# A change to a kernel

A Trainium2 kernel in raw Bass. Each change is traced through the code before it is run; then its result is given, and at the end why.

## The inputs

From the reference program:

~~~python
D_MODEL = 1024
BATCH = 1
SEQ = 1024
DEPTH = 2
GRID_W = 64
HEAD_DIM = 64
N_BRANCH = 4
BRANCH_W = 256
Q_BLOCK = 128
ROPE_THETA = 10000.0
EPS = 1e-6
NEG_INF = -1e30
MLA_HEADS = 4
MLA_Q_LORA = 256
MLA_KV_LORA = 128
MLA_NOPE = 64
MLA_ROPE = 32
MLA_V = 64
GQA_HEADS = 4
GQA_KV_HEADS = 2
DIL_PATTERNS = ((128, 1), (512, 4), (2048, 16))
DIL_GROUPS = 3
DIL_HEADS = 4
WIN_HEADS = 4
WIN_KV_HEADS = 2
WIN_HALF = 128
WIN_BLOCK = 128
T5_BUCKETS = 32
T5_MAX_DIST = 1024
T5_HEADS = DIL_GROUPS * DIL_HEADS + WIN_HEADS
IN_WIDTHS = (
    MLA_Q_LORA, MLA_KV_LORA, MLA_ROPE,
    GQA_HEADS * HEAD_DIM, GQA_KV_HEADS * HEAD_DIM, GQA_KV_HEADS * HEAD_DIM,
    DIL_GROUPS * DIL_HEADS * HEAD_DIM, DIL_GROUPS * DIL_HEADS * HEAD_DIM, DIL_GROUPS * DIL_HEADS * HEAD_DIM,
    WIN_HEADS * HEAD_DIM, WIN_KV_HEADS * HEAD_DIM, WIN_KV_HEADS * HEAD_DIM,
    N_BRANCH * BRANCH_W,
    N_BRANCH * D_MODEL,
)
IN_WIDTH = sum(IN_WIDTHS)
_drawn_inputs = setup_inputs
def setup_inputs(seed: int = 0) -> dict:
    key = jax.random.key(seed)
    ks = jax.random.split(key, 16)
    f32 = jnp.float32
    def nrm(k, shape, scale):
        return jax.random.normal(k, shape, f32) * scale
    def gain(k, shape):
        return 1.0 + 0.05 * jax.random.normal(k, shape, f32)
    return {
        "x": nrm(ks[0], (BATCH, SEQ, D_MODEL), 1.0),
        "norm_g": gain(ks[1], (DEPTH, D_MODEL)),
        "w_in": nrm(ks[2], (DEPTH, D_MODEL, IN_WIDTH), D_MODEL ** -0.5),
        "mla_q_norm_g": gain(ks[3], (DEPTH, MLA_Q_LORA)),
        "mla_kv_norm_g": gain(ks[4], (DEPTH, MLA_KV_LORA)),
        "w_mla_q_up": nrm(ks[5], (DEPTH, MLA_Q_LORA, MLA_HEADS * (MLA_NOPE + MLA_ROPE)), MLA_Q_LORA ** -0.5),
        "w_mla_kv_up": nrm(ks[6], (DEPTH, MLA_KV_LORA, MLA_HEADS * (MLA_NOPE + MLA_V)), MLA_KV_LORA ** -0.5),
        "gqa_q_norm_g": gain(ks[7], (DEPTH, HEAD_DIM)),
        "gqa_k_norm_g": gain(ks[8], (DEPTH, HEAD_DIM)),
        "win_sink": nrm(ks[9], (DEPTH, WIN_HEADS), 0.5),
        "t5_table": nrm(ks[10], (T5_BUCKETS, T5_HEADS), 0.2),
        "w_branch": nrm(ks[11], (DEPTH, N_BRANCH, BRANCH_W, D_MODEL), BRANCH_W ** -0.5),
        "w_out": nrm(ks[12], (DEPTH, D_MODEL, D_MODEL), D_MODEL ** -0.5),
        "final_norm_g": gain(ks[13], (D_MODEL,)),
    }
def setup_inputs(seed=0):
    import zlib
    import numpy as np
    out = dict(_drawn_inputs(seed))
    spreads = {}
    factors = {'norm_g': 6.371,
     'mla_q_norm_g': 8.0,
     'mla_kv_norm_g': 8.0,
     'gqa_q_norm_g': 8.0,
     'gqa_k_norm_g': 8.0,
     'win_sink': 8.0,
     't5_table': 4.069}
    for name, (base, spread) in spreads.items():
        noise = np.random.default_rng([zlib.crc32(name.encode()), seed]).standard_normal(out[name].shape)
        drawn = base * np.exp(spread * noise) if base else spread * noise
        out[name] = jnp.asarray(drawn.astype(out[name].dtype))
    for name, factor in factors.items():
        out[name] = (out[name] * factor).astype(out[name].dtype)
    return out
~~~

## The kernel

This version passes the check below. Parts that the changes do not touch are left out, as marked.

~~~python
from contextlib import ExitStack
import numpy as np
import concourse.bass as bass
from concourse import mybir
F32 = mybir.dt.float32
F32R = mybir.dt.float32r
ALU = mybir.AluOpType
ACT = mybir.ActivationFunctionType
AX = mybir.AxisListType
P = 128
S = 1024
D = 1024
DEPTH = 2
ST = S // P
KC = D // P
HALF = 512
NB = 4
BW = 256
BC = BW // P
HD = 64
HEADS = 4
EPS = 1e-6
# ... lines 23 to 25 left out
A_Q, A_KV, A_KR = 256, 128, 32
A_W = A_Q + A_KV + A_KR
# ... lines 28 to 58 left out
    for kind, ((half, dilation), stride) in enumerate(zip(PATTERNS + ((WIN, 1),), STRIDES + (1,))):
# ... lines 60 to 85 left out
    def settle(self):
        self.eng.wait_ge(self.sem, self.n)
def build(nc, x, norm_g, w_in, q_norm_g, kv_norm_g, w_q_up, w_kv_up, gqa_q_g, gqa_k_g, win_sink,
          t5_table, w_branch, w_out, final_g, c_onehot, c_mask, c_rope_a, c_rope_b, c_ident,
          out):
    with ExitStack() as ctx:
        def sb(name, shape, dt=F32):
            return ctx.enter_context(nc.sbuf_tensor(name, shape, dt))
# ... lines 94 to 103 left out
        xh = sb("xh", [P, KC, S], F32R)
        xl = sb("xl", [P, KC, S], F32R)
# ... lines 106 to 108 left out
        acc_m = acc[:, :].rearrange("p (k s) -> p k s", k=KC)
        ak_high, ak_rest = (acc_split[:, o:o + 4 * S].rearrange("p (h s) -> p h s", h=HEADS) for o in (0, 4 * S))
        rows_split = lent("rows_split", [P, 12 * P])
# ... lines 112 to 116 left out
        yh = sb("yh", [P, BC, S], F32R)
        toep_rows = lent("toep_rows", [HEADS, 4, TOEP], F32)
        yl = sb("yl", [P, BC, S], F32R)
# ... lines 120 to 126 left out
        gs_split = lent("gs_split", [P, BC, S])
        gs = sb("gs", [P, BC, S])
# ... lines 129 to 133 left out
        araw = att[:, 4096 - ST * A_W:].rearrange("p (t c) -> p t c", t=ST)
# ... lines 135 to 139 left out
        pt_split = lent("pt_split", [P, 2 * HALF])
# ... lines 141 to 146 left out
        bk_stack = sb("bk_stack", [P, 2, 2, S], F32R)
# ... lines 148 to 158 left out
        A_RING = 4
# ... lines 160 to 170 left out
        halfpow = sb("halfpow", [P, 64])
        stat = sb("stat", [P, 64])
        var = sb("var", [P, 64])
        rstd = sb("rstd", [P, 64])
        cst = sb("cst", [P, 4, 2, REC])
        U_MAX = 32
        mx = sb("mx", [P, U_MAX])
        nm = sb("nm", [P, U_MAX])
        ssum = sb("ssum", [P, U_MAX])
# ... lines 180 to 187 stand in the diff
        prob_flat = prob[:, :, :].rearrange("p b n -> p (b n)")
        pt_flat = ptsb[:, :, :].rearrange("p b n -> p (b n)")
        onehot = gs[0:T5_BUCKETS, :, :].rearrange("b c s -> b (c s)").rearrange("b (k o) -> b k o", k=4)
# ... lines 191 to 209 left out
        pair_out = pt_flat[:, 0:4 * P].rearrange("p (b n) -> p b n", b=2)
        xg = att[:, 0:2 * S].rearrange("p (b k t) -> p b k t", b=2, k=KC)
# ... lines 212 to 217 stand in the diff
        consts_in = sem("consts_in")
        ident_in = sem("ident_in")
# ... lines 220 to 238 left out
        var_set = each_layer("var_set")
        rstd_set = each_layer("rstd_set")
# ... lines 241 to 243 left out
        xh_set = each_layer("xh_set")
        xl_set = each_layer("xl_set")
# ... lines 246 to 251 left out
        silu_done = each_layer("silu_done")
        t_ready = each_layer("t_ready")
        t_freed_dve = each_layer("t_freed_dve")
# ... lines 255 to 257 left out
        cq_set = each_layer("cq_set")
# ... lines 259 to 265 left out
        lg_ready = each_layer("lg_ready")
# ... lines 267 to 275 left out
        yn_set = each_layer("yn_set")
# ... lines 277 to 280 left out
        yh_set = each_layer("yh_set")
        yl_set = each_layer("yl_set")
        mg_ready = each_layer("mg_ready")
        sig_set = each_layer("sig_set")
        mg_done = each_layer("mg_done")
        gates_done = each_layer("gates_done")
        gates_ahead = each_layer("gates_ahead")
# ... lines 288 to 290 left out
        dve_chain = sem("dve_chain")
# ... lines 292 to 299 left out
        tiles = []
# ... lines 301 to 303 left out
        tgroups = []
# ... lines 305 to 309 left out
        def wait_tbank(eng, g, l):
            if g >= 2:
                who, n = tgroups[g - 2]
                eng.wait_ge((t_freed_dve if who == "dve" else t_freed_act)[l], n)
        units = []
# ... lines 315 to 334 left out
        branches = []
        for n in range(NB):
# ... lines 337 to 365 left out
            elif n == 2:
                for g, r in enumerate(STRIDES):
                    L = S // r
# ... lines 369 to 446 left out
        def plan_units(u0, u1, y_by_tile, passes=()):
# ... lines 448 to 550 left out
        def freed(l, f):
            signal, count = fill_freed_at[f]
            return signal[l], count
# ... lines 554 to 558 left out
        def inc(ins, signal, n=1):
            ins.then_inc(signal, n)
# ... lines 561 to 680 left out
                    for t in p["tiles"]:
# ... lines 682 to 714 left out
        def _(pe):
# ... lines 716 to 721 left out
            for l in range(DEPTH):
# ... lines 723 to 730 left out
                def by_channel(dst, t, half, ks=range(KC), act=None):
                    toks = slice(half * HALF, (half + 1) * HALF)
                    ah, al = act or (xh, xl)
# ... lines 734 to 737 left out
                def window_tokens(w, r):
                    c, k0, m = w
                    lo = c + r * k0
                    return vT[:, lo:lo + r * (m - 1) + 1:r]
                def wait_fill(f):
                    if fill_bank[f] in fill_bank[:f]:
                        before = f - 1 - fill_bank[:f][::-1].index(fill_bank[f])
                        pe.wait_ge(*freed(l, before))
# ... lines 746 to 748 left out
                def one_product(dst, t, half, m, ks=range(KC), act=None):
                    i, form = divmod(m, 3)
                    k = ks[i]
                    toks = slice(half * HALF, (half + 1) * HALF)
                    w = (wh, wh, wl)[form][:, t % 2, k, :]
                    ah, al = act or (xh, xl)
# ... lines 755 to 766 left out
                def value_transposes(p, v):
                    g, idx, rows = p["v_groups"][v]
                    if v == 0:
                        pe.wait_ge(*freed(l, p["fill"] + (5 if "g" in p else 7)))
# ... lines 771 to 776 left out
                def wait_operands(p):
                    if "g" not in p:
                        pe.wait_ge(t_freed_act[l], tgroups[p["v_groups"][-1][0]][1])
                    pe.wait_ge(*freed(l, p["fill"] + (3 if "g" in p else 5)))
                    pe.wait_ge(stack_twice[l], 4 * fill_copy[p["fill"] + 1][2])
                    if p is branches[2]["passes"][0]:
                        pe.wait_ge(*freed(l, p["fill"] + 5))
                def merge_part(m0, m1):
                    mms = 3 * WSLOT
                    for m in range(m0, m1):
                        h, i = divmod(m, mms)
                        t = branches[2]["merge_tiles"][h // 2]
                        count = 4 * KC + h
                        if i == 0:
                            pe.wait_ge(w_split[l], t + 1)
                            if h:
                                pe.wait_ge(sig_set[l], count)
                        if i == FILL_MMS and h:
                            pe.wait_ge(mg_done[l], count)
                        if i < FILL_MMS:
                            one_product(ps[:, 2, :], t, h % 2, i)
                        else:
                            ins = one_product(ps[:, 3, :], t, h % 2, i - FILL_MMS, range(KC, WSLOT), (yh, yl))
                            if i == mms - 1:
                                inc(ins, mg_ready[l])
                def tok_step(t, kk, st, bank, w):
# ... lines 803 to 809 stand in the diff
                        pe.matmul(dst, ah, bl, start=False, stop=False, skip_group_check=True)
                        ins = pe.matmul(dst, al, bh, start=False, stop=last, skip_group_check=True)
                    return ins
                def tok_product(tt, w, enter, ready, banks=range(ST), ahead=0, kks_ahead=2):
# ... lines 814 to 831 left out
                def tok_ahead(st):
                    if l:
                        pe.wait_ge(out_added[l - 1], ST + 4 + st + 1)
                    pe.wait_ge(xl_set[l], st + 1)
                    for kk in range(2):
                        pe.wait_ge(w_split[l], tok_a[kk] + 1)
# ... lines 838 to 871 left out
                def values(s, u0):
# ... lines 873 to 878 left out
                    for g, chunks in u["groups"]:
                        who, count = tgroups[g]
                        pe.wait_ge(t_freed_dve[l] if who == "dve" else t_freed_act[l], count)
# ... lines 882 to 899 left out
                def dense_attention(b):
                    u0, u1 = b["span"]
                    y = iter(b["y"])
                    for s, begun, paired, tiles_of in dense_steps(b):
                        for st in tiles_of(s - 6):
# ... lines 905 to 910 stand in the diff
                        if paired(s - 4):
                            pair = (s - 4) // 2
                            pe.wait_ge(pair_emptied[l], pair + 1)
                            for e, v in enumerate(pair_units(pair)):
# ... lines 915 to 918 left out
                        if paired(s - 3):
# ... lines 920 to 922 left out
                            pe.wait_ge(t_freed_dve[l], tgroups[u["groups"][-1][0]][1])
# ... lines 924 to 946 left out
                def enter_a(kk, st):
                    if kk == 0:
                        pe.wait_ge(xl_set[l], st + 1)
                tok_product(tok_a, A_W, enter_a, tok_ready[l], A_BANKS, AHEAD)
                merged = 0
                for b in branches:
# ... lines 953 to 958 left out
                    for i, t in enumerate(b["gate_tiles"] if n == 1 else []):
                        pe.wait_ge(w_split[l], t + 1)
                        for half in range(2):
                            pe.wait_ge(mg_done[l], merged - 3 + 2 * i + half)
                            fill(f + 2 * i + half, t, half)
                    if n == 3:
                        def dilated_y(half):
                            pe.wait_ge(yn_set[l], half + 1)
                            for st in range(half * 4, half * 4 + 4):
                                y_transposes(branches[2]["y"][st], yc[:, half, st % 4, :])
                        for j, t in enumerate(p["tiles"]):
# ... lines 970 to 978 left out
                    for j, t in enumerate(p["tiles"]):
# ... lines 980 to 982 left out
                        for half in range(2):
                            if n == 2 and j < 2:
                                pe.wait_ge(mg_done[l], merged - 3 + 2 * j + half)
                            fill(f + 2 * j + half, t, half)
                    if n == 3:
                        for i, t in enumerate(b["gate_tiles"]):
                            pe.wait_ge(w_split[l], t + 1)
                            for half in range(2):
                                fill(b["gate_fill"] + 2 * i + half, t, half)
# ... lines 992 to 998 stand in the diff
                            fills_part(b["gate_fill"], b["gate_tiles"], PREP_PART * s, PREP_PART * (s + 1))
                            if s < ST:
                                g = b["prep"]["cq", s]
                                pe.wait_ge(cq_set[l], s + 1)
# ... lines 1003 to 1007 left out
                            if 0 <= s - 1 < ST:
                                i = s - 1
                                pe.wait_ge(t_freed_dve[l], tgroups[b["prep"]["cq", i]][1])
# ... lines 1011 to 1030 left out
                    if n < 2:
                        if n == 0:
# ... lines 1033 to 1039 stand in the diff
                            pe.wait_ge(yl_set[l], 2 * 3)
                    if n < 2:
                        dense_attention(b)
                    y = iter(b["y"])
                    ring = units[u0]["ring"]
                    lt, lv, ly = lags(u0)
                    keys_tile = branches[3]["passes"][0]["tiles"][:1]
                    if n >= 2:
                        for s in range(u0, u1 + ly):
                            k, i = divmod(s - u0, 16)
                            if s < u1:
                                if n == 2 and k and i == 0:
                                    wait_operands(b["passes"][k])
# ... lines 1053 to 1058 stand in the diff
                                values(s - lv, u0)
                            if u0 <= s - lt < u1:
# ... lines 1061 to 1068 left out
                                    fills_part(b["gate_fill"], b["gate_tiles"] + keys_tile, GATE_PART * i, GATE_PART * (i + 1))
                            if n == 2 and s >= u1:
                                m = GATE_PART * 16 + TAIL_PART * (s - u1)
                                fills_part(b["gate_fill"], b["gate_tiles"] + keys_tile, m, m + TAIL_PART)
# ... lines 1073 to 1087 left out
                    if n == 3:
                        pe.wait_ge(mg_done[l], merged)
                    pe.wait_ge(exp_done[l], b["passes"][-1]["units"][1])
                    last_y = b["y"][-1]
                    pe.wait_ge(t_freed_dve[l], tgroups[last_y][1])
# ... lines 1093 to 1097 left out
                    for i, t in enumerate(b["merge_tiles"]):
                        pe.wait_ge(w_split[l], t + 1)
                        for half in range(2):
                            if merged % 16 >= 4:
                                pe.wait_ge(mg_done[l], merged - 3)
# ... lines 1103 to 1106 left out
                            if i == 0:
                                pe.wait_ge(yl_set[l], 2 * n + half + 1)
                            if merged % 16 >= 2:
                                pe.wait_ge(mg_done[l], merged - 1)
# ... lines 1111 to 1121 left out
                def enter_out(kk, st):
                    if kk == 0 and st not in (4, 5):
                        pe.wait_ge(mg_done[l], merged + (st - 3 if st < 4 else st - 7))
                    if st == 0:
                        pe.wait_ge(xl_set[l], ST + 2 * kk + 2)
                tok_product(out_tiles[:4], HALF, enter_out, out_ready[l])
                for st in range(ST):
                    bank = 4 + st % 4
                    pe.wait_ge(out_added[l], bank + 1 if st < 4 else ST + st - 3)
                    toks = slice(st * P, (st + 1) * P)
                    for kk in range(4):
# ... lines 1133 to 1139 stand in the diff
                            ins = pe.matmul(ps[:, bank, :], al, bh, start=False, stop=kk == 3 and k == 1)
                    inc(ins, out_ready[l])
# ... lines 1142 to 1144 left out
        def _(act):
# ... lines 1146 to 1162 left out
            chain = Chain(act, act_chain)
            rows_normed(0)
            for l in range(DEPTH):
# ... lines 1166 to 1208 left out
                def empty_fill(p, j, n):
# ... lines 1210 to 1213 left out
                    bank = ps[:, fill_bank[f], :]
# ... lines 1215 to 1218 left out
                    for e in range(2):
                        own = slice(e * HD, (e + 1) * HD)
                        high = stack_at(p, kind, j, e)[0]
                        inc(act.activation(place(high[own, :]), seen(bank[own, :]), ACT.Copy,
                                           scale=-SCALE if kind == "q" else 1.0), stack_high[l])
                def empty_values(p, v, n):
                    g, idx, rows = p["v_groups"][v]
# ... lines 1226 to 1233 stand in the diff
                def silu_sigmoid(b, j):
                    f = b["gate_fill"] + j
                    c, half = divmod(j, 2)
                    if b["n"] == 3:
                        act.wait_ge(yl_set[l], 2 * 2 + half + 1)
                    act.wait_ge(fill_ready[l], f + 1)
                    inc(act.activation(gs[:, c, half * HALF:(half + 1) * HALF], ps[:, fill_bank[f], :],
# ... lines 1241 to 1250 stand in the diff
                for b in branches:
                    n = b["n"]
                    if n in (1, 2):
                        act.wait_ge(mg_done[l], merged)
                    if n == 1:
                        for j in range(2 * BC):
                            silu_sigmoid(b, j)
                    p = b["passes"][0]
                    if n == 2:
                        for j in range(2 * len(p["tiles"])):
                            empty_fill(p, j, n)
                    if n == 3:
                        split_high(2)
                        for j in (6, 7):
                            empty_fill(p, j, n)
                        for j in range(2):
# ... lines 1267 to 1271 left out
                    if n == 0:
                        for s in range(1, ST + 4):
# ... lines 1274 to 1289 left out
                            if 0 <= s - 3 < ST:
# ... lines 1291 to 1294 left out
                                toks = slice(i * P, (i + 1) * P)
# ... lines 1296 to 1303 left out
                    lt, lv, ly = lags(u0)
                    if n < 2:
# ... lines 1306 to 1310 left out
                        for s, begun, paired, _ in dense_steps(b):
# ... lines 1312 to 1315 left out
                            if paired(s - 3):
                                pair = (s - 3) // 2
                                act.wait_ge(pair_ready[l], pair + 1)
                                if pair >= 2:
                                    act.wait_ge(pv_done[l], 2 * pair - 2)
# ... lines 1321 to 1349 left out
                                for j in range(2 * len(after["tiles"])):
                                    if i == emptied_in(j):
                                        empty_fill(after, j, n)
                    if n == 2:
                        act.wait_ge(lg_ready[l], u1)
                        for j in range(2):
                            empty_fill(branches[3]["passes"][0], j, 3)
                        for half in range(2):
                            act.wait_ge(dil_diff[l], half + 1)
                            inc(act.activation(d_exp, d_arg, ACT.Exp), dil_exp[l])
                            act.wait_ge(yn_set[l], 1)
                            for j in range(2 + 2 * half, 4 + 2 * half):
                                empty_fill(branches[3]["passes"][0], j, 3)
# ... lines 1363 to 1381 stand in the diff
                            for g, high in zip(branches[1]["prep"][st], (bq_stack, bk_stack[:, :, 0, :])):
                                act.wait_ge(t_ready[l], g + 1)
                                c = high.shape[1]
# ... lines 1385 to 1391 stand in the diff
        def _(dve):
            dve.memset(halfpow[:, :], -0.5).then_inc(halfpow_set, 1)
            dve.wait_ge(consts_in, 16 * 3)
            dve.tensor_scalar(table, table, -1.0, None, ALU.mult).then_inc(table_negated, 1)
            dve.wait_ge(toep_made, 4)
            dve.tensor_tensor(toep_rows[:, :, :], ps[0:HEADS, 0:4, :], maskrow[:, :, :], ALU.add).then_inc(toep_masked, 1)
            dve.wait_ge(ident_in, 16)
            dve.tensor_tensor(fold[:, :], ident[:, 0:HD], ident[:, HD:2 * HD], ALU.add).then_inc(fold_set, 1)
            def row_gains(m, st):
# ... lines 1401 to 1403 left out
                if st >= 2:
                    dve.wait_ge(xh_set[m], st - 1)
                    dve.wait_ge(xl_set[m], st - 1)
# ... lines 1407 to 1413 left out
            def row_rests(m, st):
                toks = slice(st * P, (st + 1) * P)
                dve.wait_ge(xh_set[m], st + 1)
# ... lines 1417 to 1426 left out
            chain = Chain(dve, dve_chain)
# ... lines 1428 to 1434 left out
            for l in range(DEPTH):
                def step(ins):
                    chain.add(ins)
                    chain.settle()
# ... lines 1439 to 1450 stand in the diff
                    if u["who"] == "act":
# ... lines 1452 to 1460 left out
                    if s - u["ring"] >= u0:
                        dve.wait_ge(t_ready[l], units[s - u["ring"]]["groups"][-1][0] + 1)
# ... lines 1463 to 1493 left out
                    inc(dve.tensor_scalar(yn[:, u["st"] % 2, h * HD:(h + 1) * HD], u["o"],
                                          rs[:, s % U_MAX:s % U_MAX + 1], None, ALU.mult), o_freed_dve[l])
                def gated(g, st):
                    toks = slice(st * P, (st + 1) * P)
# ... lines 1498 to 1501 left out
                for st in range(ST):
# ... lines 1503 to 1505 left out
                    chain.add(dve.tensor_tensor_reduce(
                        prob_flat[:, 0:A_Q], araw[:, st, 0:A_Q], araw[:, st, 0:A_Q], 1.0 / A_Q, 0.0, ALU.mult, ALU.add,
                        stat[:, 2 * st:2 * st + 1]))
# ... lines 1509 to 1516 stand in the diff
                    dve.wait_ge(silu_set[l], b["n"] * 2 * BC + j + 1)
                    inc(dve.tensor_tensor(gs[:, c, toks], ps[:, fill_bank[b["gate_fill"] + j], :], gs[:, c, toks],
                                          ALU.mult), silu_done[l])
                def stack_rests(p, f):
# ... lines 1521 to 1524 left out
                    _, count, _ = fill_copy[f]
                    place, seen = fill_tokens(p, half)
                    bank = ps[:, fill_bank[f], :]
                    base = STACKS_B + 2 * (count - 1)
                    for e in range(2):
                        own, other = slice(e * HD, (e + 1) * HD), slice((1 - e) * HD, (2 - e) * HD)
                        high, rest = stack_at(p, kind, j, e)
                        dve.wait_ge(stack_high[l], base + e + 1)
                        if kind == "q":
                            ins = dve.scalar_tensor_tensor(place(rest[other, :]), seen(bank[own, :]), -SCALE,
                                                           place(high[own, :].bitcast(F32)), ALU.mult, ALU.subtract)
                            continue
                        ins = dve.tensor_tensor(place(rest[own, :]), seen(bank[own, :]),
                                                place(high[own, :].bitcast(F32)), ALU.subtract)
# ... lines 1539 to 1545 stand in the diff
                    dve.wait_ge(sig_set[l], count + 1)
                    if count < 2 * KC:
                        inc(dve.tensor_tensor(dst, ps[:, bank, :], sg, ALU.mult), mg_done[l])
                    else:
                        step(dve.tensor_tensor(sg, ps[:, bank, :], sg, ALU.mult))
                        inc(dve.tensor_tensor(dst, dst, sg, ALU.add), mg_done[l])
                merged = 0
                for b in branches:
                    n = b["n"]
                    if n in (1, 3):
# ... lines 1556 to 1567 stand in the diff
                            if s < ST:
                                g = b["prep"]["cq", s]
# ... lines 1570 to 1607 left out
                            if 0 <= s - 3 < ST:
                                i = s - 3
                                g = b["prep"]["k", i]
                                toks = slice(i * P, (i + 1) * P)
                                dve.wait_ge(ak_set[l], i + 1)
# ... lines 1613 to 1618 stand in the diff
                    y = iter(b["y"])
                    lt, lv, ly = lags(u0)
                    def rest_part(x, part):
                        g = units[x]["groups"][part][0]
                        dve.wait_ge(pt_high[l], 2 * x + part + 1)
                        slot, some = x % SLOTS, slice(4 * part, 4 * part + 4)
                        inc(dve.tensor_tensor(pt_slots[:, slot, 1, some, :],
# ... lines 1626 to 1631 stand in the diff
                            maxima(s, u0)
                        if paired(s - 5):
# ... lines 1634 to 1641 left out
                    if n >= 2:
                        for s in range(u0, u1 + ly):
# ... lines 1644 to 1649 left out
                            if u0 <= s - lt < u1:
                                for g, chunks in units[s - lt]["groups"]:
                                    if tgroups[g][0] == "dve":
# ... lines 1653 to 1656 left out
                                        while i < len(chunks):
# ... lines 1658 to 1660 left out
                                            ins = dve.tensor_copy(ptsb[0:m, pg % 2, i * P:k * P],
                                                                  ps[0:m, 4 + g % 2, i * P:k * P])
# ... lines 1663 to 1668 stand in the diff
                                h = (s - u0) // 2 - 1
                                merge_product(4 * KC + h, h, 3, sig_mid[:, h % 2, :])
# ... lines 1671 to 1673 left out
                                for j in range(2 * len(after["tiles"])):
# ... lines 1675 to 1680 left out
                    if n == 2:
# ... lines 1682 to 1684 left out
                        for half in range(2):
# ... lines 1686 to 1692 left out
                            for g in range(GROUPS):
                                ins = dve.tensor_tensor(d_arg4[:, g], d_min, field(g, HD), ALU.subtract)
# ... lines 1695 to 1715 left out
                                    stack_rests(windowed, f)
                            for st in range(half * 4, half * 4 + 4):
# ... lines 1718 to 1728 stand in the diff
                    if n == 0:
                        for st in range(ST):
# ... lines 1731 to 1733 left out
                    for i in range(2 * KC):
                        c, half = divmod(i, 2)
                        if n == 0 and half == 0 and c < 4:
# ... lines 1737 to 1740 left out
                            for st in (2 * c, 2 * c + 1):
                                step(dve.tensor_tensor(b_cos, b_rows[st], b_rows[st], ALU.mult))
                                step(dve.tensor_reduce(stat[:, 6 * st:6 * st + 6],
# ... lines 1744 to 1750 stand in the diff
                                    return a.rearrange("p (h c) -> p h c", h=6)
                                def part(a, x1):
# ... lines 1753 to 1772 left out
                                    dve.wait_ge(t_ready[l], branches[1]["prep"][st - 1][1] + 1)
                                over = [P, 6, 2, HD]
# ... lines 1775 to 1782 stand in the diff
                            st = i - KC
                            gq, gk = branches[1]["prep"][st]
                            toks = slice(st * P, (st + 1) * P)
                            dve.wait_ge(stack_high[l], 2 * st + 1)
                            rest = bq_stack[HD:, :, toks]
                            inc(dve.tensor_tensor(rest, ps[HD:, 4 + gq % 2, :].rearrange("p (c t) -> p c t", c=HEADS),
                                                  rest.bitcast(F32), ALU.subtract), t_freed_dve[l])
                            dve.wait_ge(stack_high[l], 2 * st + 2)
# ... lines 1791 to 1797 stand in the diff
                    dve.wait_ge(x_in[st], 16 * (l + 2))
                    dve.wait_ge(out_ready[l], st + 1)
                    inc(dve.tensor_tensor(dst, ps[:, st, :], dst, ALU.add), out_added[l])
# ... lines 1801 to 1814 left out
        def _(pool):
# ... lines 1816 to 1819 left out
            for l in range(DEPTH):
                highs = 2 if l else 0
                ahead_tiles = branches[1]["merge_tiles"][:2] + branches[3]["merge_tiles"][:1]
                def split_ahead(t):
# ... lines 1824 to 1826 left out
                    raw, high, rest = (a[:, t % 2, :, 0:w] for a in (wraw2, wh2, wl2))
# ... lines 1828 to 1830 left out
                def split(t):
                    nonlocal highs
                    source, parts, branch, kk = tiles[t]
                    w = sum(p[1] for p in parts)
                    pool.wait_ge(raw_in[t % 2], 16 * loads_by(t, l))
                    late = t in out_tiles[4:]
# ... lines 1837 to 1841 left out
                    elif t - 2 in ahead_tiles:
                        pool.wait_ge(gates_ahead[l], 2 * ahead_tiles.index(t - 2) + 2)
                        parts = [tuple(a[:, t % 2, k, 0:w] for a in (wraw, wh, wl))
                                 for k in (slice(0, KC), slice(KC, WSLOT))]
# ... lines 1846 to 1853 stand in the diff
                            pool.wait_ge(gates_done[l], 1)
# ... lines 1855 to 1859 left out
                        ins = pool.tensor_tensor(rest, raw, high.bitcast(F32), ALU.subtract)
                    inc(ins, w_split[l])
                def power(i, lo, hi):
                    pool.wait_ge(var_set[l], i + 1)
                    inc(pool.tensor_tensor(rstd[:, lo:hi], var[:, lo:hi], halfpow[:, lo:hi], ALU.pow), rstd_set[l])
                twices = 0
                def keys_twice(p):
                    nonlocal twices
                    pool.wait_ge(w_split[l], splits)
                    for f in range(p["fill"], p["fill"] + 2):
                        pool.wait_ge(*freed(l, f))
# ... lines 1871 to 1877 left out
                twice_after = {p["tiles"][0] + (2 if "g" in p else 3): p for b in branches[2:] for p in b["passes"]}
                def queries(pair):
                    st, h = pair // HEADS * 2, pair % HEADS
                    ring = aq_ring[pair % A_RING]
                    src = aqT[0:QA, h, st * P:(st + 2) * P]
                    pool.wait_ge(t_freed_act[l], tgroups[branches[0]["prep"]["q", st + 1]][1])
                    if pair == A_RING // 2:
                        pool.wait_ge(up_ready[l], ST)
                    if pair >= A_RING:
                        pool.wait_ge(lg_ready[l], 2 * (pair - A_RING) + 2)
                    inc(pool.tensor_copy(ring[0:QA, 0, :], src), aq_high[l])
                    pool.wait_ge(aq_high[l], pair + 1)
                    inc(pool.tensor_tensor(ring[0:QA, 1, :], src, ring[0:QA, 0, :].bitcast(F32), ALU.subtract), aq_set[l])
                tok_b = branches[1]["tok_tiles"]
                for t in range(len(tiles)):
# ... lines 1893 to 1904 left out
                    if t == tok_b[1]:
                        for pair in range(A_RING, 2 * ST):
                            queries(pair)
                    splits = t + 1
# ... lines 1909 to 1917 stand in the diff
                for st in range(ST):
# ... lines 1919 to 1934 left out
~~~

## The check

Each version is built for the chip and then run in the instruction-level simulator with its race detector on. The run must end, and the outputs must be finite and agree with the reference within bounds. A version can fail by a data race, a semaphore race, a deadlock, NaN or inf, wrong values, a read of memory that it has not written, or a refusal by the build. The simulator fills memory that was never written with NaN and refuses most reads of bytes that still belong to an earlier tile.

## Change 1, to the kernel above

~~~diff
--- before.py
+++ after.py
@@ -180,8 +180,11 @@
         rs = sb("rs", [P, U_MAX])
         vT = prob[:, 1, :]
         late_w = [[a.rearrange("p (k c) -> p k c", k=2) for a in pair]
-                  for pair in [(bk_stack[:, i, 0, :], bk_stack[:, i, 1, :]) for i in range(2)] +
+                  for pair in [(gs_split[:, 0, :], gs_split[:, 1, :]), (pt_split[:, :], rows_split[:, 0:S])] +
                   [(y[:, 0, :], y[:, 1, :]) for y in (yh, yl)]]
+        merged_parts = [(bk_stack[:, k, 0, :], bk_stack[:, k, 1, :]) if k < 2 else (xh[:, k, :], xl[:, k, :])
+                        for k in range(KC)]
+        x_parts = [(xh[:, k, :], xl[:, k, :]) for k in range(KC)]
         wraw2 = wraw[:, :, 0:KC, :].rearrange("p b (k x) c -> p b k (x c)", k=2)
         wh2 = wh[:, :, 0:KC, :].rearrange("p b (k x) c -> p b k (x c)", k=2)
         wl2 = wl[:, :, 0:KC, :].rearrange("p b (k x) c -> p b k (x c)", k=2)
@@ -212,6 +215,7 @@
         sig = gs[:, :, :].rearrange("p c s -> p (c s)").rearrange("p (b n) -> p b n", b=4)
         fin_g = att[:, 0:D]
         squares = att[:, 2 * S:4 * S].rearrange("p (b n) -> p b n", b=2)
+        warm = sb("warm", [P, 1])
         ps = ctx.enter_context(nc.psum_tensor("ps", [P, 8, HALF], F32))
         def each_layer(name, n=DEPTH):
             return [sem(f"{name}_{i}") for i in range(n)]
@@ -803,7 +807,7 @@
                     toks = slice(st * P, (st + 1) * P)
                     dst = ps[:, bank, 0:w]
                     for k in range(2):
-                        ah, al = xh[:, 2 * kk + k, toks], xl[:, 2 * kk + k, toks]
+                        ah, al = (a[:, toks] for a in (merged_parts if tiles[t][0] == "out" else x_parts)[2 * kk + k])
                         bh, bl = wh2[:, t % 2, k, 0:w], wl2[:, t % 2, k, 0:w]
                         first, last = kk == 0 and k == 0, kk == 3 and k == 1
                         pe.matmul(dst, ah, bh, start=first, stop=False, skip_group_check=True)
@@ -905,6 +909,8 @@
                             pe.wait_ge(o_freed_dve[l], units[s - 6]["o_count"])
                             y_transposes(next(y), yn[:, st % 2, :])
                         if begun(s):
+                            if s == u0 + 1:
+                                pe.wait_ge(*freed(l, b["gate_fill"] + 3))
                             if s - 2 >= u0:
                                 pe.wait_ge(exp_done[l], s - 1)
                             logits(s)
@@ -992,7 +998,7 @@
                             if i == 0:
                                 for v in range(len(p["v_groups"])):
                                     value_transposes(p, v)
-                        pe.wait_ge(silu_done[l], 4 * 2 * BC)
+                        pe.wait_ge(*freed(l, b["gate_fill"] + 1))
                     if n == 0:
                         pe.wait_ge(upw_in, 32 * (l + 1))
                         for s in range(ST + 3):
@@ -1033,7 +1039,7 @@
                             pe.wait_ge(t_freed_dve[l], tgroups[b["prep"]["k", ST - 1]][1])
                         else:
                             pe.wait_ge(t_freed_dve[l], tgroups[b["prep"][ST - 1][1]][1])
-                        pe.wait_ge(*freed(l, p["fill_end"] - 1))
+                        pe.wait_ge(*freed(l, b["gate_fill"] + 1))
                     else:
                         wait_operands(p)
                         if n == 3:
@@ -1053,6 +1059,8 @@
                                 if s - 2 >= u0:
                                     pe.wait_ge(nm_set[l], s - 1)
                                 logits(s)
+                            if n == 3 and s - lv == u0:
+                                pe.wait_ge(*freed(l, b["gate_fill"] + 3))
                             if u0 <= s - lv < u1:
                                 if n == 2 and (s - lv - u0) % 16 == 0:
                                     pe.wait_ge(t_freed_act[l], tgroups[b["passes"][(s - lv - u0) // 16]["v_groups"][-1][0]][1])
@@ -1133,7 +1141,7 @@
                         if st == 0:
                             pe.wait_ge(w_split[l], out_tiles[4 + kk] + 1)
                         for k in range(2):
-                            ah, al = xh[:, 2 * kk + k, toks], xl[:, 2 * kk + k, toks]
+                            ah, al = (a[:, toks] for a in merged_parts[2 * kk + k])
                             bh, bl = late_w[kk][0][:, k, :], late_w[kk][1][:, k, :]
                             pe.matmul(ps[:, bank, :], ah, bh, start=kk == 0 and k == 0, stop=False)
                             pe.matmul(ps[:, bank, :], ah, bl, start=False, stop=False)
@@ -1226,8 +1234,11 @@
                     dst = cv[p["hp"]] if n == 2 else bv
                     empty_group(g, dst[0:rows, idx[0]:idx[0] + len(idx), :],
                                 ps[0:rows, 4 + g % 2, 0:len(idx) * P].rearrange("p (t c) -> p t c", c=P))
-                def merge_gate(count, bank, dst, ring):
-                    act.wait_ge(mg_ready[l], count + 1)
+                def merge_gate(count, bank, dst, ring, ahead=0):
+                    if ahead:
+                        act.wait_ge(gates_ahead[l], ahead)
+                    else:
+                        act.wait_ge(mg_ready[l], count + 1)
                     if count % 16 >= ring:
                         act.wait_ge(mg_done[l], count + 1 - ring)
                     inc(act.activation(dst, ps[:, bank, :], ACT.Sigmoid), sig_set[l])
@@ -1241,10 +1252,10 @@
                                        ACT.Sigmoid), silu_set[l])
                 def merged_high(k):
                     act.wait_ge(mg_done[l], 6 * KC + 2 * k + 2)
-                    inc(act.activation(xh[:, k, :], acc_m[:, k, :], ACT.Copy), xh_set[l])
-                def split_high(n):
-                    act.wait_ge(t_freed_dve[l], tgroups[branches[n]["y"][-1]][1])
-                    for half in range(2):
+                    inc(act.activation(merged_parts[k][0], acc_m[:, k, :], ACT.Copy), xh_set[l])
+                def split_high(n, halves=range(2)):
+                    for half in halves:
+                        act.wait_ge(t_freed_dve[l], tgroups[branches[n]["y"][4 * half + 3]][1])
                         toks = slice(half * HALF, (half + 1) * HALF)
                         inc(act.activation(yh[:, :, toks], gs[:, :, toks], ACT.Copy), yh_set[l])
                 merged = 0
@@ -1363,19 +1374,22 @@
                     if n == 2:
                         merged += 2 * KC
                         continue
-                    split_high(n)
+                    split_high(n, (0,))
+                    if n:
+                        act.activation(warm[:, :], halfpow[:, 0:1], ACT.Sigmoid)
+                    split_high(n, (1,))
                     if n == 0:
                         for st in range(ST):
                             act.wait_ge(tok_ready[l], ST + st + 1)
                             act.activation(b_rows[st], ps[:, st, 0:BW + P], ACT.Copy)
                             inc(act.activation(vb[st][:, :, 0:HD], ps[:, st, BW + P:].rearrange("p (h c) -> p h c", h=2),
                                                ACT.Copy), tok_freed[l])
-                    act.wait_ge(yl_set[l], 2 * (n + 1))
                     for i in range(2 * KC):
-                        if merged == 8 * KC - 1:
-                            act.wait_ge(gates_done[l], 1)
-                            merged_high(0)
-                        merge_gate(merged, merged % 4, sig[:, merged % 4, :], 4)
+                        if i < 2:
+                            act.wait_ge(yl_set[l], 2 * n + i + 1)
+                        if n == 3 and i in (4, 6):
+                            merged_high(i // 2 - 2)
+                        merge_gate(merged, merged % 4, sig[:, merged % 4, :], 4, (0, i + 1, 0, i + 5)[n] if i < (0, 4, 0, 2)[n] else 0)
                         merged += 1
                         if n == 0 and i >= KC:
                             st = i - KC
@@ -1385,7 +1399,8 @@
                                 inc(act.activation(high[:, :, st * P:(st + 1) * P],
                                                    ps[:, 4 + g % 2, 0:c * P].rearrange("p (c t) -> p c t", c=c),
                                                    ACT.Copy), stack_high[l])
-                for k in range(1, KC):
+                act.wait_ge(gates_done[l], 1)
+                for k in range(2, KC):
                     merged_high(k)
                 rows_normed(l + 1)
         @block.vector
@@ -1439,12 +1454,15 @@
                 chain.add(dve.tensor_scalar(gqg[:, 0, :], gqg[:, 0, :], -SCALE, None, ALU.mult))
                 chain.add(dve.tensor_scalar(nsink[:, :], sink[:, :], -1.0, None, ALU.mult))
                 pg = 0
-                powers = 0
-                def rsqrt_mean(n):
-                    nonlocal powers
-                    inc(dve.tensor_scalar(var[:, 0:n], stat[:, 0:n], 1.0, EPS, ALU.mult, ALU.add), var_set[l])
-                    powers += 1
-                    dve.wait_ge(rstd_set[l], powers)
+                def mean_set(lo, hi):
+                    inc(dve.tensor_scalar(var[:, lo:hi], stat[:, lo:hi], 1.0, EPS, ALU.mult, ALU.add), var_set[l])
+                def scale_latents(s):
+                    if s % 4 == 0:
+                        dve.wait_ge(rstd_set[l], s // 4 + 1)
+                    dve.tensor_scalar(araw[:, s, 0:A_Q], araw[:, s, 0:A_Q], rstd[:, 2 * s:2 * s + 1],
+                                      None, ALU.mult)
+                    inc(dve.tensor_scalar(araw[:, s, A_Q:A_Q + A_KV], araw[:, s, A_Q:A_Q + A_KV],
+                                          rstd[:, 2 * s + 1:2 * s + 2], None, ALU.mult), cq_set[l])
                 def maxima(s, u0):
                     u = units[s]
                     dve.wait_ge(lg_ready[l], s + 1)
@@ -1509,8 +1527,11 @@
                     chain.add(dve.tensor_tensor_reduce(
                         prob_flat[:, A_Q:A_Q + A_KV], araw[:, st, A_Q:A_Q + A_KV], araw[:, st, A_Q:A_Q + A_KV], 1.0 / A_KV, 0.0,
                         ALU.mult, ALU.add, stat[:, 2 * st + 1:2 * st + 2]))
-                chain.settle()
-                rsqrt_mean(2 * ST)
+                    if st % 4 == 3:
+                        chain.settle()
+                        mean_set(2 * st - 6, 2 * st + 2)
+                    if st == 5:
+                        scale_latents(0)
                 def silu(b, j):
                     c, half = divmod(j, 2)
                     toks = slice(half * HALF, (half + 1) * HALF)
@@ -1539,7 +1560,8 @@
                     inc(ins, stack_rest[l])
                 def merged_rest(k):
                     dve.wait_ge(xh_set[l], ST + k + 1)
-                    inc(dve.tensor_tensor(xl[:, k, :], acc_m[:, k, :], xh[:, k, :].bitcast(F32), ALU.subtract), xl_set[l])
+                    high, rest = merged_parts[k]
+                    inc(dve.tensor_tensor(rest, acc_m[:, k, :], high.bitcast(F32), ALU.subtract), xl_set[l])
                 def merge_product(count, i, bank, sg):
                     c, half = divmod(i, 2)
                     dst = acc_m[:, c, half * HALF:(half + 1) * HALF]
@@ -1556,12 +1578,6 @@
                         for j in range(2 * BC):
                             silu(b, j)
                     if n == 0:
-                        def scale_latents(s):
-                            dve.tensor_scalar(araw[:, s, 0:A_Q], araw[:, s, 0:A_Q], rstd[:, 2 * s:2 * s + 1],
-                                              None, ALU.mult)
-                            inc(dve.tensor_scalar(araw[:, s, A_Q:A_Q + A_KV], araw[:, s, A_Q:A_Q + A_KV],
-                                                  rstd[:, 2 * s + 1:2 * s + 2], None, ALU.mult), cq_set[l])
-                        scale_latents(0)
                         for s in range(ST + 4):
                             if s + 1 < ST:
                                 scale_latents(s + 1)
@@ -1613,6 +1629,11 @@
                                 inc(dve.tensor_tensor(ak_rest[0:QA, :, toks],
                                                       ps[0:QA, 4 + g % 2, :].rearrange("p (h t) -> p h t", h=HEADS),
                                                       ak_high[0:QA, :, toks].bitcast(F32), ALU.subtract), t_freed_dve[l])
+                    def y_rests(n, half):
+                        toks = slice(half * HALF, (half + 1) * HALF)
+                        dve.wait_ge(yh_set[l], 2 * n + half + 1)
+                        inc(dve.tensor_tensor(yl[:, :, toks], gs[:, :, toks], yh[:, :, toks].bitcast(F32),
+                                              ALU.subtract), yl_set[l])
                     u0, u1 = b["span"]
                     if n == 3:
                         dve.wait_ge(bias_in[3], 16 * HEADS * (l + 1))
@@ -1626,6 +1647,8 @@
                                               ps[:, 4 + g % 2, :].rearrange("p (j t) -> p j t", t=P),
                                               pt_slots[:, slot, 0, some, :].bitcast(F32), ALU.subtract), t_freed_dve[l])
                     for s, begun, paired, tiles_of in dense_steps(b) if n < 2 else []:
+                        if s == u1 + 5:
+                            y_rests(n, 0)
                         for st in tiles_of(s - 6):
                             gated(next(y), st)
                         if begun(s):
@@ -1663,6 +1686,8 @@
                                             i = k
                                         inc(ins, t_freed_dve[l])
                                     pg += 1
+                            if n == 3 and s == u1 + ly - 1:
+                                y_rests(n, 0)
                             if n != 2 and u0 <= s - ly < u1 and units[s - ly]["head"] == HEADS - 1:
                                 gated(next(y), units[s - ly]["st"])
                             if n == 3 and s > u0 and (s - u0) % 2 == 0 and s - u0 <= 4 * KC:
@@ -1718,11 +1743,9 @@
                                 gated(b["y"][st], st)
                         for f in range(windowed["fill"] + 4, windowed["fill"] + 6):
                             stack_rests(windowed, f)
-                    for half in range(2):
-                        toks = slice(half * HALF, (half + 1) * HALF)
-                        dve.wait_ge(yh_set[l], 2 * n + half + 1)
-                        inc(dve.tensor_tensor(yl[:, :, toks], gs[:, :, toks], yh[:, :, toks].bitcast(F32),
-                                              ALU.subtract), yl_set[l])
+                    if n == 2:
+                        y_rests(n, 0)
+                    y_rests(n, 1)
                     if n == 2:
                         merged += 2 * KC
                         continue
@@ -1744,7 +1767,8 @@
                                                        b_cos.rearrange("p (h c) -> p h c", h=6), AX.X, ALU.add))
                         if n == 0 and half == 0 and c == 3:
                             step(dve.tensor_scalar(stat[:, 0:6 * ST], stat[:, 0:6 * ST], 1.0 / HD, None, ALU.mult))
-                            rsqrt_mean(6 * ST)
+                            mean_set(0, 6 * ST)
+                            dve.wait_ge(rstd_set[l], 3)
                         if n == 0 and c >= 4:
                             for st in (2 * (c - 4) + half,):
                                 def heads(a):
@@ -1775,8 +1799,8 @@
                                 inc(dve.tensor_tensor(b_out, heads(b_cos).unsqueeze(2).to_broadcast(over),
                                                       heads(b_sin).unsqueeze(2).to_broadcast(over), ALU.add), rope_set[l])
                                 dve.wait_ge(rope_set[l], ST + st + 1)
-                        if merged == 8 * KC - 1:
-                            merged_rest(0)
+                        if n == 3 and i in (5, 7):
+                            merged_rest(i // 2 - 2)
                         merge_product(merged, i, 6 + merged % 2, sig[:, merged % 4, :])
                         merged += 1
                         if n == 0 and c >= 4:
@@ -1791,7 +1815,7 @@
                             inc(dve.tensor_tensor(bk_stack[:, :, 1, toks],
                                                   ps[:, 4 + gk % 2, 0:2 * P].rearrange("p (c t) -> p c t", c=2),
                                                   bk_stack[:, :, 0, toks].bitcast(F32), ALU.subtract), t_freed_dve[l])
-                for k in range(1, KC):
+                for k in range(2, KC):
                     merged_rest(k)
                 for st in range(ST):
                     dst = acc_x[:, st, 0:HALF]
@@ -1846,8 +1870,8 @@
                     else:
                         parts = [tuple(a[:, t % 2, 0:WSLOT if branch is not None else KC, 0:w] for a in (wraw, wh, wl))]
                     for part, (raw, high, rest) in enumerate(parts):
-                        if late and i < 2:
-                            pool.wait_ge(lg_ready[l], len(units))
+                        if late and i == 0:
+                            pool.wait_ge(mg_done[l], 8 * KC)
                         elif late:
                             pool.wait_ge(mg_ready[l], 8 * KC)
                         elif t == out_tiles[1]:
@@ -1909,9 +1933,10 @@
                     if t in twice_after:
                         keys_twice(twice_after[t])
                     if t == branches[0]["gate_tiles"][0]:
-                        power(0, 0, 2 * ST)
+                        power(0, 0, ST)
+                        power(1, ST, 2 * ST)
                     if t == branches[0]["merge_tiles"][4]:
-                        power(1, 0, 6 * ST)
+                        power(2, 0, 6 * ST)
                 if l + 1 < DEPTH:
                     for t in range(2):
                         split_ahead(t)
~~~

### Trace

1. The diff, in order.
- `late_w`: the first two late tiles move from `bk_stack` to `gs_split` and `pt_split`/`rows_split`. New `merged_parts` and `x_parts`.
- `warm` [P, 1]: a new SBUF tensor.
- `tok_step` and the late out loop: their `ah, al` come from `merged_parts`, in `tok_step` from `x_parts` where `tiles[t][0]` is not `"out"`.
- Dense loop, n == 3 and pre-attention waits: `freed(...)` at `gate_fill + 1`, then `+ 3`.
- `merge_gate`: an `ahead` argument that waits on `gates_ahead` in place of `mg_ready`.
- `merged_high`, `split_high`: new destination, one wait per half.
- ACT merge phase: `warm` activation, `yl_set` waits per half, two merged highs at i = 4 and 6, `gates_done` moved down.
- DVE: `mean_set` in two parts, `scale_latents(0)` at st == 5, `y_rests` per half, merged rests at i = 5 and 7.
- Pool: the first late tile's wait becomes `mg_done` 64, and there are three powers.

2. Reciprocal roots. `mean_set(2 * st - 6, 2 * st + 2)` gives (0, 8) at st = 3 and (8, 16) at st = 7. Pool runs `power(0, 0, ST)` and `power(1, ST, 2 * ST)`, the same ranges. `scale_latents` waits `rstd_set` 1 at s = 0 and 2 at s = 4; the third mean waits 3. Does the wait at st = 5 block the power it needs? `power(0)` needs `var_set` 1, sent at st = 3. `power(1)` needs `var_set` 2, sent after DVE passes st = 5. The values close. Pool reaching the gate tile depends on PE finishing the first three A tiles; the lines that empty those PSUM banks are left out.

3. `warm`. ACT reads `halfpow[:, 0:1]`, filled by DVE's first memset, and writes one fp32 column that nothing reads. ACT has waited on many later DVE increments by then, so the source is written. Sigmoid of -0.5 is finite. SBUF growth is tiny.

4. Merged parts. For n == 3, `merged` starts at 48. At i = 4, `merged_high(0)` waits `mg_done` 6*8+2 = 50; ACT has issued sigmoids 48 to 51, so DVE can reach 50. At i = 6 it waits 52, and DVE can reach that also. DVE at i = 5 waits `xh_set` ST+1, sent by ACT at i = 4; at i = 7, ST+2. No cycle. Chunks 2 to 7 still overwrite `xh` only after `act.wait_ge(gates_done[l], 1)`. PE's `enter_out` waits `xl_set` ST+2*kk+2, which matches. The tile name tested by `tiles[t][0] == "out"` is built in left-out lines.

5. Late weights. `sig` covers all of `gs`. Do new writes to `gs_split` meet sigmoid data, if it lies on those bytes? Pool first waits `mg_done[l], 8 * KC` = 64, after DVE's last product. This also follows PE's last attention reads of `ptsb`. The placement of `rows_split` is left out.

6. `y` halves. `y_rests(n, 0)` waits `yh_set` 2n+1, and ACT's half 0 waits only for y group 3. Could ACT overwrite `yh` while PE still reads it for branch 2's merges, in branch 3? `merge_part` sends `mg_ready` after each branch product, and DVE's count 47 requires sigmoid 48. Those come from `merge_gate` without `ahead`, which waits `mg_ready`; the callers inside ACT's loop are left out, yet `sig_set` must reach 48 before merge 48 is counted. In dense branches, `y_rests(n, 0)` at s == u1+5 follows the last gating of tiles 0 to 3; the range of `dense_steps` is left out, though `tiles_of(s - 6)` puts its last unit at that step.

7. Sigmoid ring against `gs`. `sig[:, 0]` is `gs[:, 0, 0:512]`, half 0, free after `yl_set` 2n+1. `sig[:, 1]` is half 1 and waits 2n+2. Slots 2 and 3 come later. This closes: `act.wait_ge(yl_set[l], 2 * n + i + 1)`.

8. Gates ahead. `(0, i + 1, 0, i + 5)[n] if i < (0, 4, 0, 2)[n] else 0` gives, for n = 1, values 1, 2, 3, 4 at i = 0 to 3, and for n = 3, values 5 and 6 at i = 0 and 1. Pool waits `2 * ahead_tiles.index(t - 2) + 2`, so six increments for three tiles agree. These count gate products computed before the branch input is ready. For the sigmoid's own read of bank `merged % 4`, the gate product is what matters.

9. What did the old wait order besides that? DVE's `merge_product(merged, i, 6 + merged % 2, sig[:, merged % 4, :])` reads two things: the sigmoid, and `ps[:, bank, :]` with bank 6 or 7, which holds PE's branch product. Does DVE wait for that product itself? The function is printed whole across the diff and listing: `c, half = divmod(i, 2)`, `dst = ...`, then `dve.wait_ge(sig_set[l], count + 1)`, then the reads. It has no wait on `mg_ready`. The caller adds only n == 0 work, and `merged_rest` at i = 5 or 7 when n = 3. So the order PE product → `mg_ready` → ACT sigmoid → `sig_set` → DVE was the cover for banks 6 and 7.

10. First trip for n = 1: merged = 16, i = 0. ACT waits `yl_set` 3 and `gates_ahead` 1. `count % 16 >= ring` is 0 >= 4, so no `mg_done` wait follows. It sends `sig_set` 17. PE also waits `yl_set` `2 * n + half + 1` = 3 before its product from `yh`/`yl`, and signals `mg_ready` 17 at the end. Both are released by the same increment. DVE, on `sig_set` 17, runs `step(dve.tensor_tensor(sg, ps[:, bank, :], sg, ALU.mult))` on bank 6. Nothing orders this read with PE's writes to bank 6.

11. Could another DVE wait supply the order? Before this trip DVE runs `y_rests(1, 1)`, which waits `yh_set` 4, sent by ACT after the half 1 split. ACT waits there for a y group, not for a merge product. PE issues the product after the y transposes, so those cannot imply it. For i = 1, bank 7, ACT waits `yl_set` 4 and `gates_ahead` 2, again not `mg_ready`. At i = 4, `ahead` is 0 and `mg_ready` 21 returns. For n = 3, i = 0 and 1 have the same gap. The Trainium skill's PSUM page says a TensorE write and a VectorE read on one bank and quadrant at once collide, and nothing arbitrates; it asks for a semaphore guard per bank.

12. The PE gate waits. `freed(gate_fill + 1)` before the first logits and `+ 3` later rely on the fill bank map, which is left out. No contradiction is printed.

13. Weighing. The missing PE-to-DVE order on banks 6 and 7 is structural and occurs in layer 0 at branch 1's first merge. Wrong sums could follow, but the unordered access to PSUM comes first and a race detector should report it. No certain deadlock appears earlier. The forecast is a data race between PE's branch product and DVE's `merge_product`.

Verdict before the run: it fails with a data race (chance of passing: 4 in 100).

### Result

The version failed with a data race.

~~~text
PsumBankConflict: PSUM bank conflict (core 0): DVE READ(ps) and the earlier PE WRITE(ps) both use PSUM bank 6, partitions 0-31, and nothing orders them: the earlier instruction is PE instruction #2826 and engine DVE is only synchronized with PE instructions through #2820.
Prior Instruction I-4121 :  PE Matmult out=[dt.float32@ps_set+3072:[[4096, 128], [1, 512]]] in=[dt.float32r@yh_set+1024:[[2048, 128], [1, 512]], dt.float32r@wl_set+1152:[[2560, 128], [1, 128]]] start_tensor_calc=False stop_tensor_calc=True tile_size=(128, 128) tile_position=(0, 0)  update:S[mg_ready_0]++1
Current Instruction I-21877 : DVE TensorTensor wait:S[sig_set_0]>=17 out=[dt.float32@gs_set:[[2048, 128], [1, 512]]] in=[dt.float32@ps_set+3072:[[4096, 128], [1, 512]], dt.float32@gs_set:[[2048, 128], [1, 512]]] op=AluOpType.mult  update:S[dve_chain]++1
~~~

## Trying a fix

Steps 9 and 10 found it: PE #2826, updating `mg_ready_0`, writes bank 6 (offset 3072); DVE, released by `sig_set_0` 17, knows PE only through #2820. `merge_product` needs its own `mg_ready` wait, covering every `ahead` case, bank 7 and branch 3 included, while sigmoids stay early.

~~~diff
--- before.py
+++ after.py
@@ -1567,4 +1567,5 @@
                     dst = acc_m[:, c, half * HALF:(half + 1) * HALF]
                     dve.wait_ge(sig_set[l], count + 1)
+                    dve.wait_ge(mg_ready[l], count + 1)
                     if count < 2 * KC:
                         inc(dve.tensor_tensor(dst, ps[:, bank, :], sg, ALU.mult), mg_done[l])
~~~

`mg_ready` rises on PE's last matmul of each product, so `count + 1` orders the read of bank 6 or 7 after it. `mg_done` 50 still implies PE's earlier `bk_stack` reads. No cycle appears: PE needs only `yl_set` and older `mg_done` counts. The new homes of the late weights, `rows_split` and `pt_split`, rest on left-out lines and remain the main risk, since the first failure stopped before them. Chance of passing: 83 in 100.

The patched version failed with a data race.

~~~text
RaceCondition: Single-core race (core 0)
WRITE(yh) without proper synchronization with prior op READ(dil_late) which is DVE instruction #975, but this WRITE is only synchronized with DVE instructions through #974.
Prior Instruction I-22805 : DVE TensorTensor wait:S[dil_exp_0]>=2 out=[dt.float32@ptsb_set+32:[[1024, 128], [1, 16]]] in=[dt.float32@ptsb_set+80:[[1024, 128], [1, 16]], dt.float32@dil_late_set+65:[[3168, 128], [66, 16]]] op=AluOpType.mult  update:S[dve_chain]++1
Current Instruction I-18738 : ACT Activation wait:S[t_freed_dve_0]>=276 out=[dt.float32r@yh_set:[[2048, 128], [1024, 2], [1, 512]]] in=[dt.float32@gs_set:[[2048, 128], [1024, 2], [1, 512]], 0, 1, 0] func=ActivationFunctionType.Copy  update:S[yh_set_0]++1
~~~

### A second try, on top of the first

The first fault is gone; one that it hid now shows. ACT's write of `yh`, released by `t_freed_dve_0` 276, follows DVE only through #974, while DVE #975 still reads `dil_late`; the message treats the two as overlapping memory. In branch 2 the `gated` calls stand inside `for half in range(2)`, so y group 3 is freed before the second half's dilated arithmetic, here released by `dil_exp_0` 2. The old `split_high` waited for `["y"][-1]`, gated after that arithmetic; the change's `[4 * half + 3]` lets half 0 go early. A repair needs the last group before either half of branch 2. DVE starts `y_rests(2, 0)` only after that loop, so the other branches alone need the early halves; their printed loops show no such later `dil_late` read.

~~~diff
--- before.py
+++ after.py
@@ -1256,5 +1256,5 @@
                 def split_high(n, halves=range(2)):
                     for half in halves:
-                        act.wait_ge(t_freed_dve[l], tgroups[branches[n]["y"][4 * half + 3]][1])
+                        act.wait_ge(t_freed_dve[l], tgroups[branches[n]["y"][-1 if n == 2 else 4 * half + 3]][1])
                         toks = slice(half * HALF, (half + 1) * HALF)
                         inc(act.activation(yh[:, :, toks], gs[:, :, toks], ACT.Copy), yh_set[l])
~~~

For `n == 2` both halves again wait for y group 7, which DVE frees after its last `dil_late` read, as in the passing kernel. No cycle arises: DVE asks for `yh_set` 5 only after gating all eight tiles. Branches 0, 1 and 3 keep their early halves. The late weights in `gs_split`, `pt_split` and `rows_split`, and layer 1's reuse of those bytes, have still not been reached and depend on left-out lines. Chance of passing: 76 in 100.

The patched version passed the check.

The run confirms both patches together; the first alone failed, the second was not run alone, and nothing ran on a chip. They cure the faults, yet branch 2's half 0 now also waits for `gated` on tiles 4 to 7, more order than the `dil_late` read needs; its early split is given up. The second try's "A repair needs the last group before either half of branch 2" is therefore too strict: half 0 needs only an event that follows DVE's last `dil_late` read. That this read precedes y group 7, and that other branches lack one, rests on left-out lines. Try 1's "PE needs only `yl_set` and older `mg_done` counts" omits `pe.wait_ge(w_split[l], t + 1)`.

## Why change 1 failed

Two rules decide the case. The Trainium skill's PSUM page: a TensorE write and a VectorE read in one bank and quadrant must be ordered, and the hardware does not arbitrate. The passing kernel had that order through ACT's unconditional `act.wait_ge(mg_ready[l], count + 1)`, which the `ahead` cases dropped. A chip can be harmed, by a collision or by reading an unfinished product (not run).

The second rule is for bytes that two names share: the new writer must be ordered after every reader of the old contents. The passing kernel's `split_high` waited once, before both halves, for the branch's last y group. In branch 2 that wait also covered DVE's read of `dil_late` in the second half; the lines between are left out, but with the same wait put back for branch 2 the check passed. A finished y group says that its own columns of `gs`, the source of the copy, are ready, but says nothing of later reads of other tiles under the destination.

The trace in hindsight. Steps 9 to 11 decided the first failure and hold. The trace has one omission, and the second run showed it. Step 1 noted one wait per half in `split_high`, and step 6 asked only whether PE still reads `yh`; it did not ask what else the wait for branch 2's last y group had covered. That was DVE's read of `dil_late`, which no printed line of the kernel shows and which the first failure hid. Branch 3's pair at i = 0 and 1, named in step 11, had the same gap as branch 1, and the wait in `merge_product` closes it; no run showed it failing. Steps 2, 4, 5, 6 and 12 leaned on left-out lines (bank emptying, tile names, `rows_split` placement, ACT's callers, the fill map). The patched version passed with those parts of the change as they were, so no fault showed there.

To carry over. When a wait on one engine is swapped for an earlier event, list everything that it ordered, on its own engine and downstream. Here the sigmoid's wait also guarded DVE's read of another PSUM bank, and the wait for the last y group also guarded a tile that shares bytes with the destination.
